# A change to a kernel

A Trainium2 kernel in raw Bass. Each change is traced through the code before it is run; then its result is given, and at the end why.

## The inputs

From the reference program:

~~~python
D_MODEL = 1024
BATCH = 1
SEQ = 512
DEPTH = 2
GRID_W = 64
CTX_LEN = 256
N_MIXERS = 4
N_MOD = 9
EPS = 1e-6
ROPE_BASE = 10000.0
Q_BLOCK = 128
NEG_INF = -1e30
D_FF = 2816
POOL_WINDOWS = (2, 4, 8, 16)
POOL_GROUPS = len(POOL_WINDOWS)
POOL_G = D_MODEL // POOL_GROUPS
DIFF_HEADS = 8
DIFF_DH = D_MODEL // (2 * DIFF_HEADS)
MLA_HEADS = 16
MLA_Q_RANK = 384
MLA_KV_RANK = 256
MLA_NOPE = 64
MLA_ROPE = 32
MLA_V = D_MODEL // MLA_HEADS
NA_HEADS = 16
NA_DH = D_MODEL // NA_HEADS
NA_KH = 8
NA_KW = 16
kernel_name = 'hybrid_interleaved_dit_ctx_prefix'
_drawn_inputs = setup_inputs
def setup_inputs(seed: int = 0) -> dict:
    key = jax.random.key(seed)
    ks = iter(jax.random.split(key, 40))
    D = D_MODEL
    def nrm(shape, s):
        return jax.random.normal(next(ks), shape, jnp.float32) * s
    def gain(shape):
        return 1.0 + nrm(shape, 0.05)
    nA, nB, nC, nD = (n_layers_of(m) for m in range(N_MIXERS))
    return {
        'x': nrm((BATCH, SEQ, D), 1.0),
        'c': nrm((BATCH, D), 1.0),
        'ctx': nrm((BATCH, CTX_LEN, D), 1.0),
        'c_ctx': nrm((D,), 1.0),
        'ada_w': nrm((DEPTH, D, N_MOD * D), 0.5 * D ** -0.5),
        'ada_b': nrm((DEPTH, N_MOD * D), 0.02),
        'norm_g': gain((DEPTH, 3, D)),
        'ffn_w_in': nrm((DEPTH, 2, D, 2 * D_FF), D ** -0.5),
        'ffn_w_out': nrm((DEPTH, 2, D_FF, D), D_FF ** -0.5),
        'pool_w': nrm((nA, POOL_GROUPS, POOL_G, POOL_G), POOL_G ** -0.5),
        'pool_b': nrm((nA, POOL_GROUPS, POOL_G), 0.02),
        'pool_scale': gain((nA, D)),
        'diff_w_qkv': nrm((nB, D, 3 * D), D ** -0.5),
        'diff_qk_g': gain((nB, 2, DIFF_DH)),
        'diff_lambda': nrm((nB, 4, DIFF_DH), 0.1),
        'diff_sub_g': gain((nB, 2 * DIFF_DH)),
        'diff_w_o': nrm((nB, D, D), D ** -0.5),
        'mla_w_dq': nrm((nC, D, MLA_Q_RANK), D ** -0.5),
        'mla_q_g': gain((nC, MLA_Q_RANK)),
        'mla_w_uq': nrm((nC, MLA_Q_RANK, MLA_HEADS * (MLA_NOPE + MLA_ROPE)), MLA_Q_RANK ** -0.5),
        'mla_w_dkv': nrm((nC, D, MLA_KV_RANK + MLA_ROPE), D ** -0.5),
        'mla_kv_g': gain((nC, MLA_KV_RANK)),
        'mla_w_ukv': nrm((nC, MLA_KV_RANK, MLA_HEADS * (MLA_NOPE + MLA_V)), MLA_KV_RANK ** -0.5),
        'mla_qk_g': gain((nC, 2, MLA_NOPE + MLA_ROPE)),
        'mla_w_o': nrm((nC, MLA_HEADS * MLA_V, D), (MLA_HEADS * MLA_V) ** -0.5),
        'na_w_qkv': nrm((nD, D, 3 * D), D ** -0.5),
        'na_qk_g': gain((nD, 2, NA_DH)),
        'na_rpb': nrm((nD, NA_HEADS, 2 * NA_KH - 1, 2 * NA_KW - 1), 0.5),
        'na_w_o': nrm((nD, D, D), D ** -0.5),
    }
def setup_inputs(seed=0):
    import zlib
    import numpy as np
    out = dict(_drawn_inputs(seed))
    spreads = {}
    factors = {'pool_b': 8.0,
     'pool_scale': 3.896,
     'diff_qk_g': 7.379,
     'diff_lambda': 3.151,
     'diff_sub_g': 5.537}
    for name, (base, spread) in spreads.items():
        noise = np.random.default_rng([zlib.crc32(name.encode()), seed]).standard_normal(out[name].shape)
        drawn = base * np.exp(spread * noise) if base else spread * noise
        out[name] = jnp.asarray(drawn.astype(out[name].dtype))
    for name, factor in factors.items():
        out[name] = (out[name] * factor).astype(out[name].dtype)
    return out
~~~

## The kernel

This version passes the check below. Parts that the changes do not touch are left out, as marked.

~~~python
from contextlib import ExitStack
import numpy as np
import concourse.bass as bass
from concourse import mybir
F32 = mybir.dt.float32
F32R = mybir.dt.float32r
BF16 = mybir.dt.bfloat16
ALU = mybir.AluOpType
ACT = mybir.ActivationFunctionType
AX = mybir.AxisListType
P = 128
D = 1024
DC = D // P
NL, NX = 512, 256
NT = NL + NX
GRID_W = 64
D_FF = 2816
FC = D_FF // P
# ... lines 19 to 25 stand in the diff
EPS = 1e-6
WINDOWS = (2, 4, 8, 16)
PAD = max(WINDOWS) // 2
HALO = PAD
BAND = P + 2 * HALO
HEADS = 8
DH = D // (2 * HEADS)
DV = 2 * DH
TT = NT // P
QT = NL // P
SECOND_SKIP = HEADS * NL + 4 * QT * DH + 2 * TT * NL + TT * DV + 4 * NT + 2 * NL + 2 * NT + TT * DV + TT * 3 * DV + NT
# ... lines 37 to 44 stand in the diff
HK = DC // 2
Q = HK * P
PAIR_BLK = FFN_PAIRS[0] + 1 + BLK_PAIRS[1]
PAIR_WO = PAIR_BLK + BLK_PAIRS[2]
PAIR_FFN = (0, FFN_PAIRS[0] + 1, PAIR_BLK, PAIR_WO + OUT_PAIRS)
# ... lines 50 to 53 left out
ADA_CH = 3
ADA_COLS = ADA_CH * P
ADA_N = MODC // ADA_CH
ADA_FIRST = 2 * DC // ADA_CH
GROUPS = DC // 2
# ... lines 59 to 65 stand in the diff
HALF_AT = {1: (0, 0), 2: (0, 1), 4: (1, 0), 5: (1, 1)}
FIRST_AT = {2: 0, 5: 1}
OTHER_AT = {3: 0, 6: 1}
LOAD_AT = {3: 1}
PARTS3 = 3
SUM_LAG = 2
def parts_of(k):
    return [(q, f0, kp, f0 + OUT_PAIRS * q, k not in BLKS and f0 + kp == FC) for q, (f0, kp) in enumerate(FFN_PARTS[k])]
# ... lines 74 to 78 left out
def ada_unit(k, n, layer):
    if layer == 1:
        return n + ADA_FIRST
    return n - ADA_L0 if k == 0 else n + sum(ADA_L1[:k])
def spans(k, before, start, end, lag=1):
# ... lines 84 to 89 left out
def build(nc, x, ctx_in, c, c_ctx, ada_w, ada_b, norm_g, w_in, w_out, pool_w, pool_b, pool_scale,
          w_qkv, qk_g, lam_p, sub_g, w_o, rope, edge, ident_in, out):
    stack = ExitStack()
    with stack:
        def sb(name, shape, dt=F32, on=stack):
            return on.enter_context(nc.sbuf_tensor(name, shape, dt))
        def sem(name):
            return stack.enter_context(nc.semaphore(name))
        xT = sb("xT", [P, DC, NT])
        late = ExitStack()
        ostage = sb("ostage", [P, QT, D], F32, late)
        late.close()
# ... lines 102 to 104 left out
        again = ExitStack()
        w_again = sb("w_again", [P, 2, KMAX * P], F32R, again)
        again.close()
# ... lines 108 to 137 left out
        ovar = sb("ovar", [P, QT])
        orms = sb("orms", [P, QT])
        edge_sb = sb("edge_sb", [P, len(WINDOWS), 4, PAD])
        ffn = ExitStack()
        a_hi = sb("a_hi", [P, FP, NT], F32R, ffn)
        a_lo = sb("a_lo", [P, FP, NT], F32R, ffn)
        ffn.close()
        blk = ExitStack()
        KP = BLK_PARTS[2][0][1]
        b_hi = sb("b_hi", [P, KP, NT], F32R, blk)
        b_lo = sb("b_lo", [P, KP, NT], F32R, blk)
        s_part = sb("s_part", [P, 5, HK, HN], F32R, blk)
        s_skip = sb("s_skip", [P, 2 * NT], F32, blk)
        s_last = sb("s_last", [P, HK, HN], F32R, blk)
# ... lines 152 to 156 left out
        blk.close()
        ahead = ExitStack()
# ... lines 159 to 162 left out
        ahead.close()
        head = ExitStack()
# ... lines 165 to 168 left out
        head.close()
        sums = ExitStack()
        sums_skip = sb("sums_skip", [P, 4 * NT], F32, sums)
        s4_f32 = sb("s4_f32", [P, HK, HN], F32, sums)
        sums_gap = sb("sums_gap", [P, 2 * NT], F32, sums)
        sum_f32 = sb("sum_f32", [P, 4, 2, HN], F32, sums)
        sums.close()
        setup = ExitStack()
# ... lines 177 to 181 left out
        setup.close()
        rounded = ExitStack()
        first_view = sb("first_view", [P, GROUPS, DC, 2, 2 * P], F32R, rounded)
        rounded.close()
        tokens_in = ExitStack()
        tokens_skip = sb("tokens_skip", [P, GROUPS // 2, DC, 2, 2 * P], F32, tokens_in)
        xstage = sb("xstage", [P, TT, D], F32, tokens_in)
        tokens_in.close()
        pool = ExitStack()
        usb = sb("usb", [P, 2, TT, 2 * P], F32, pool)
        pool.close()
        attn = ExitStack()
# ... lines 194 to 210 left out
        attn.close()
        second = ExitStack()
        second_skip = sb("second_skip", [P, SECOND_SKIP], F32, second)
        second_raw = sb("second_raw", [P, 2, DC // 2 * P], F32, second)
        second.close()
        rest = ExitStack()
        rest_skip = sb("rest_skip", [P, SECOND_SKIP], F32, rest)
        second_rest = sb("second_rest", [P, 2, DC // 2 * P], F32R, rest)
        rest.close()
        wo_late = ExitStack()
# ... lines 221 to 224 left out
        wo_late.close()
        over = ExitStack()
        stack.enter_context(over)
        a_hold = sb("a_hold", [P, 2 * FP * NT], F32, over)
        bands = ExitStack()
        band_ends = sb("band_ends", [P, 2, len(WINDOWS), P + HALO], F32, bands)
        edge_cols = sb("edge_cols", [P, 2, len(WINDOWS), PAD], F32, bands)
        bands.close()
        sil = sb("sil", [P, NT])
        prod = sb("prod", [P, NT])
        ada = ExitStack()
        ada_raw = sb("ada_raw", [P, 2, DC // 2, ADA_COLS], F32, ada)
        ada_acc = sb("ada_acc", [P, 2, ADA_COLS], F32, ada)
        ada.close()
        sq = sb("sq", [P, 2, NT])
# ... lines 240 to 242 left out
        wins = ExitStack()
        win = sb("win", [P, 1 + len(WINDOWS), HELD], F32, wins)
        wins.close()
        ada_parts = sb("ada_parts", [P, PARTS3, 2 * ADA_COLS], BF16)
        pu = stack.enter_context(nc.psum_tensor("pu", [P, 4, 512], F32))
        pv = stack.enter_context(nc.psum_tensor("pv", [P, 4, 512], F32))
        def ps(ch, s):
            return pu[:, ch, 0:NL] if s == 0 else pu[:, 2 + ch, 0:NX]
# ... lines 251 to 269 left out
        def norm_rope(engine, step, t):
            g = 0 if t < QT else 2
            v = qkv[:, t, g * DH:2 * DV].rearrange("p (g d) -> p g d", d=DH)
            step(engine.tensor_tensor(v, v, rr[:, row_slot(t), g:4].unsqueeze(2).broadcast_to((P, 4 - g, DH)), ALU.mult))
            if t >= QT:
                engine.tensor_tensor(v, v, gqk[:, g:4, :], ALU.mult).then_inc(k_ctx_ready, 1)
                return
            for w in range(2):
                c_ = qk_c[:, w * DV:(w + 1) * DV].rearrange("p (c d) -> p c d", d=DH)
                engine.tensor_tensor(c_, v[:, 2 * w:2 * w + 2, :], rope_g[:, w, t, 0:1, :].broadcast_to((P, 2, DH)), ALU.mult)
# ... lines 280 to 282 left out
                for b in range(2):
                    last = engine.tensor_tensor(o_[:, :, :, b, :], x_[:, :, :, 1 - b, :],
                                                sn[:, :, :, b, :].broadcast_to((P, 2, 2, DH // 4)), ALU.mult)
            step(last)
            engine.tensor_tensor(qkv[:, t, 0:2 * DV], qk_c[:], qk_s[:], ALU.add).then_inc(qk_ready, 1)
        def copy_out(engine, done, run, t):
            j0, j1 = OUT_RUNS[run]
            engine.wait_ge(ot_done, QT * run + t + 1)
            src, dst = pv[:, t, 0:(j1 - j0) * P], ostage[:, t, j0 * P:j1 * P]
            i = engine.activation(dst, src, ACT.Copy) if done is not o_late[0] else engine.tensor_copy(dst, src)
# ... lines 293 to 330 left out
        sq_ready = sem("sq_ready")
# ... lines 332 to 365 left out
        blk_done = sem("blk_done")
# ... lines 367 to 481 left out
        P1, P6, P2, P5, P7, P3, P4 = range(7)
# ... lines 483 to 501 left out
        def _(sp):
# ... lines 503 to 517 left out
            def load_granule(k, n, layer):
                src = ada_w[layer - 1].rearrange("(b k p) (u n) -> p b k u n", p=P, b=2, n=ADA_COLS)
                u = ada_unit(k, n, layer)
                for b in range(2):
                    sp.wait_ge(ada_half[b], ADA_BASE[k] + n + 1)
                    sp.dma_start(ada_raw[:, b], src[:, b, :, u, :]).then_inc(ada_in[b], 16)
# ... lines 524 to 657 left out
        def _(gp):
# ... lines 659 to 665 left out
            nc.gpsimd.tensor_tensor(sel[:], ident[0:4, 0:2], ident[0:4, 2:4], ALU.add).then_inc(cs4_ready, 1)
            def add(i, step, r, x0, x1):
                if adds_before(i) + step:
                    gp.wait_ge(sqa_step, adds_before(i) + step)
                nc.gpsimd.tensor_tensor(sqa[:, r], x0, x1, ALU.add).then_inc(sqa_step, 1)
            def sum_chunks(i, at={}):
                n = NORM_N[i]
                if i in WIDE:
                    for m in range(1, DC - 4):
                        gp.wait_ge(sq_ready, sq_before(i) + m + 1)
                        add(i, m - 1, slice(0, n), (sqa if m > 1 else sq[:, 0, :])[:, 0:n], sq[:, m % 2, 0:n])
                    for s_ in range(2):
                        r = seg(i, s_)
                        for m in range(DC - 4, DC - 1):
                            gp.wait_ge(sq_ready, sq_before(i) + 4 * s_ + m + 1)
                            add(i, 3 * s_ + m - 1, r, sqa[:, r], sq[:, m % 2, r])
                        inv_rms_tokens(i, s_)
                    return
                for m in range(1, DC - 2):
                    gp.wait_ge(sq_ready, sq_before(i) + m + 1)
                    add(i, m - 1, slice(0, n), (sqa if m > 1 else sq[:, 0, :])[:, 0:n], sq[:, m % 2, 0:n])
                    if m in at:
                        at[m]()
                for s_ in range(2):
                    r = seg(i, s_)
                    gp.wait_ge(sq_ready, sq_before(i) + DC - 1 + 2 * s_)
                    add(i, DC - 3 + s_, r, sqa[:, r], sq[:, 0, r])
                    inv_rms_tokens(i, s_)
            def sum_pooled():
                i = POOL_NORM
                for s_ in range(2):
                    r = SEG[s_]
                    for m in range(1, DC - 1):
                        gp.wait_ge(sq_ready, sq_before(i) + DC * s_ + m + 1)
                        add(i, 6 * s_ + m - 1, r, (sqa if m > 1 else sq[:, 0, :])[:, r], sq[:, m % 2, r])
                    inv_rms_tokens(i, s_)
            def build_windows():
# ... lines 703 to 706 left out
                nc.gpsimd.tensor_tensor(mid, mid, ident[:], ALU.add).then_inc(win_ready, 1)
                c0, c1 = 0, HELD
                for g in range(len(WINDOWS)):
# ... lines 710 to 712 left out
                    nc.gpsimd.tensor_tensor(win[:, g + 1, c0:c1], win[:, g, c0 + up:c1 + up],
                                            win[:, g, c0 - down:c1 - down], ALU.add).then_inc(win_ready, 1)
# ... lines 715 to 718 left out
            def granule_rests(k):
                rest = ada_acc[:].rearrange("p s n -> p (s n)")
# ... lines 721 to 737 left out
            for w in range(2):
                gain = gqk[:, 2 * w:2 * w + 1, :].broadcast_to((P, QT, DH))
                nc.gpsimd.tensor_tensor(rope_g[:, w, :, 0, :], rope_sb[:, :, 0, :], gain, ALU.mult).then_inc(rope_ready, 1)
                gain = gqk[:, 2 * w:2 * w + 1, :].rearrange("p t (a b d) -> p t a b d", a=2, b=2)
                for b in range(2):
                    nc.gpsimd.tensor_tensor(halves(rope_g[:, w, :, 1, :])[:, :, :, b, :],
                                            halves(rope_sb[:, :, 1, :])[:, :, :, b, :],
                                            gain[:, :, :, 1 - b, :].broadcast_to((P, QT, 2, DH // 4)),
                                            ALU.mult).then_inc(rope_ready, 1)
            gp.wait_ge(rope_ready, 6)
            def inv_rms(h, t):
# ... lines 749 to 751 left out
                nc.gpsimd.tensor_tensor(ss[:, row_slot(t), g], ss[:, row_slot(t), g], eps4[:, g], ALU.add).then_inc(rr_step, 1)
# ... lines 753 to 786 left out
        def _(act):
            def split_hi(ch, pair, k, after=None):
                act.wait_ge(raw_ready[ch], 16 * (pair + 1))
                act.wait_ge(unit_done[ch], pair + 1 if after is None else after)
                act.activation(w_hi[:, ch, 0:k * P], w_raw[:, ch, 0:k * P], ACT.Copy).then_inc(hi_ready[ch], 1)
            def first_part(k, n):
                c = ADA_BASE[k] + n
                act.wait_ge(ada_step, DC * (c + 1) + 1)
                act.wait_ge(ada_red, c + 1)
                act.activation(ada_parts[:, 0, :], ada_acc[:].rearrange("p s n -> p (s n)"), ACT.Copy).then_inc(part_ready, 1)
            def other_parts(k, n):
                for i in range(1, PARTS3):
                    act.wait_ge(rest_ready, 2 * (ADA_BASE[k] + n) + i)
                    act.activation(ada_parts[:, i, :], ada_acc[:].rearrange("p s n -> p (s n)"), ACT.Copy).then_inc(part_ready, 1)
            def silu_pair(pair, f, n, nxt, k, p, ada, hi_first=False, next_hi=None, to=a_hi):
# ... lines 802 to 804 left out
                if hi_first:
                    split_hi(0, pair + 1, nxt)
# ... lines 807 to 809 left out
                if not hi_first and nxt:
                    if next_hi:
                        next_hi(0)
                    else:
                        split_hi(0, pair + 1, nxt)
                if ada[0]:
                    first_part(k, p - 1)
                if next_hi:
                    next_hi(1)
                elif nxt:
                    split_hi(1, pair + 1, nxt)
# ... lines 821 to 839 left out
            def second_w_hi(i, j):
                if j in (3, 5):
                    split_hi(j // 2 - 1, tail_pair(i) + 2, DC, tail_pair(i) + 2)
            def wide_hi(i, m):
                for ch in range(2):
                    split_hi(ch, wide_pair(i, 0), wide_k(i), wide_pair(i, 0) if i == 5 else None)
# ... lines 846 to 880 left out
            def next_hi(i, ch):
                split_hi(ch, tail_pair(i) + 1, DC)
# ... lines 883 to 885 left out
            def ffn_act(k, nxt):
                n = FFN_N[k]
                for q, f0, kp, p0, last in parts_of(k):
# ... lines 889 to 897 left out
                        with act.Fori(lo, hi) as f:
                            silu_pair(b + f, f, n, DC, k, p + f, ada)
                    silu_pair(b + kp - 1, kp - 1, n, kp, k, p0 + kp - 1, [beside(k, p0 + kp - 1, lag) for lag in (1, SUM_LAG)])
                    squares = last and k < 3
                    def out_pair(m, nxt_, ada):
                        p = p0 + kp + m
                        if ada[1]:
                            other_parts(k, p - SUM_LAG)
                        for ch in range(2):
                            if nxt_:
                                split_hi(ch, PAIR_FFN[k] + p + 1, nxt_)
                            if ada[0] and ch == 0:
                                first_part(k, p - 1)
                        if squares:
                            square_out(FFN_NORM[k], PAIR_FFN[k] + p, m)
                    out_pair(0, kp, [beside(k, p0 + kp, lag) for lag in (1, SUM_LAG)])
                    for lo, hi, ada in spans(k, p0 + kp, 1, OUT_PAIRS - 1, (1, SUM_LAG)):
                        with act.Fori(lo, hi) as m:
                            out_pair(m, kp, ada)
                    if k == 3 and last:
                        for run in range(2):
                            for t in range(QT):
                                copy_out(act, o_early, run, t)
                    if squares:
                        tail_act(FFN_NORM[k])
                    else:
                        out_pair(OUT_PAIRS - 1, nxt if last else DC, [beside(k, p0 + kp + OUT_PAIRS - 1, lag) for lag in (1, SUM_LAG)])
                if k in BLKS:
                    block_act(k)
            def block_w_hi(g, p, free=None):
                if p in raw_of:
                    act.wait_ge(blk_in[raw_of[p]], 16 * (g + 1))
                else:
                    act.wait_ge(blk_t, 4 * g + sum_of[p] + 1)
                if free is None:
                    act.wait_ge(blk_done, 7 * g + p - 6)
                elif p != P3 and p != P4:
                    act.wait_ge(unit_done[0 if p < P5 else 1], free)
                act.activation(w_slot(w_hi, wx_hi, p), w_source[p], ACT.Copy).then_inc(blk_hi, 1)
            def block_ahead_hi(g, pair, ch):
                for p in ((P1, P6, P2), (P5, P7))[ch]:
                    block_w_hi(g, p, pair + 1)
            def block_silu(g, half):
                if half == 0:
                    act.wait_ge(blk_done, 7 * g + P2 + 1)
                    act.activation(sil[:, BLK_HALF[0]], pu[:, 0, 0:HN], ACT.Silu).then_inc(blk_sil, 1)
                else:
                    act.wait_ge(blk_u, 5 * g + C21 + 1)
                    act.activation(sil[:, BLK_HALF[1]], sil[:, BLK_HALF[1]], ACT.Silu).then_inc(blk_sil, 1)
# ... lines 947 to 950 left out
            def block_hold(g, which, bank, p):
                act.wait_ge(blk_done, 7 * g + p + 1)
                act.activation(p_held[:, which, :], bank[:, 0:HN], ACT.Copy).then_inc(blk_held, 1)
            def block_pair_act(g, f, first, nxt, sums=False):
                if not first:
                    block_act_hi(g - 1, f - 1, 0)
                block_w_hi(g, P3, 0 if first else None)
                if not first:
                    block_silu(g - 1, 1)
                block_hold(g, 0, pu[:, 0], P1)
                if sums:
                    act.wait_ge(blk_sum, 16 * sums)
                    act.activation(s_hi[S4], s4_f32[:], ACT.Copy).then_inc(blk_shi, 1)
# ... lines 964 to 986 stand in the diff
                else:
                    act.wait_ge(blk_done, 7 * g + P7 + 1)
                    split_hi(1, *nxt)
            def block_sums_hi(z, jj):
# ... lines 991 to 993 left out
            def block_act(k):
                p0, z = BLK_AT[k], BLKS.index(k)
                b, parts = PAIR_FFN[k] + p0, BLK_PARTS[k]
# ... lines 997 to 1002 left out
                for f0, kp, whole, g0 in parts:
# ... lines 1004 to 1009 left out
                    block_silu(g0 + n - 1, 1)
                    block_act_hi(g0 + n - 1, kp - 1, 1)
                    last = f0 + kp == FC
                    def out_pair(m, ahead=False):
                        for ch in range(2):
                            if ahead:
                                block_ahead_hi(g0 + n, pair + OUT_PAIRS, ch)
                            else:
                                split_hi(ch, pair + m + 1, kp)
# ... lines 1019 to 1157 left out
            def attn_act(h, do_a, do_b, do_c):
# ... lines 1159 to 1172 left out
                if do_a:
# ... lines 1174 to 1176 left out
                    elif h:
                        act.wait_ge(qkv_done, TT * HEADS)
                        for ch in range(2):
                            split_hi(ch, PAIR_WO, DC)
# ... lines 1181 to 1185 left out
                if not do_a:
# ... lines 1187 to 1190 left out
                    act.activation(ob[:], pu[:, 0, :], ACT.Square).then_inc(osq_ready, 1)
                if do_b:
                    act.wait_ge(pv_done, g + 1)
                    act.activation(oT[:, bass.ds(g, 1), :].rearrange("p o q -> p (o q)"), pu[:, 0, :],
# ... lines 1195 to 1275 left out
        def _(pe):
# ... lines 1277 to 1391 left out
            def turn_out(run):
                j0, j1 = OUT_RUNS[run]
                for ch in range(2):
                    pe.wait_ge(psum_used[ch], PAIRS - 1 + run)
                for t in range(QT):
                    if run:
                        pe.wait_ge(o_early, QT * (run - 1) + t + 1)
# ... lines 1399 to 1445 left out
            def block_pe(k):
# ... lines 1447 to 1451 left out
                def product(g, p):
# ... lines 1453 to 1460 left out
                    last.then_inc(blk_done, 1)
                def block_pair(g, pair=None, sums=0):
# ... lines 1463 to 1471 left out
                    if sums:
                        pe.wait_ge(blk_h, 7 * sums - 1)
# ... lines 1474 to 1483 left out
                    if sums:
                        pe.wait_ge(blk_h, 7 * sums)
# ... lines 1486 to 1629 left out
            def score(g, i):
# ... lines 1631 to 1636 left out
                for b in range(2):
                    ks = slice(b * KEYS, (b + 1) * KEYS)
                    for n, (q_, k_) in enumerate(((qT_hi, kT_hi), (qT_hi, kT_lo), (qT_lo, kT_hi))):
                        for c in range(2):
                            d = slice(c * DH, (c + 1) * DH)
                            last = pe.matmul(pu[:, 2 * c + b, 0:KEYS], q_[d, i * P:(i + 1) * P], k_[d, ks],
# ... lines 1643 to 1652 left out
            def values(g):
# ... lines 1654 to 1656 left out
                for k in range(TT):
                    for n, (v_, a_) in enumerate(((vs_hi, aT_hi), (vs_hi, aT_lo), (vs_lo, aT_hi))):
                        last = pe.matmul(pu[:, 0, :], v_[:, k, :], a_[:, k, :], start=(k == 0 and n == 0),
# ... lines 1660 to 1671 left out
            def out_sums(g):
                pe.wait_ge(osq_ready, g + 1)
                pe.wait_ge(exp_done, 2 * QT * (h_of(g) + 1) + 4)
                for t in range(QT):
                    last = pe.matmul(pu[:, 3, t:t + 1], ob[:, t * P:(t + 1) * P], ones[:, 0:1], start=True, stop=True)
# ... lines 1677 to 1679 left out
            def out_spread(g):
                pe.wait_ge(orms_ready, g + 1)
                for t in range(QT):
                    last = pe.matmul(pu[:, 2, t * P:(t + 1) * P], orms[:, t:t + 1].broadcast_to((P, P)), ident[:],
# ... lines 1684 to 1866 left out
        def _(dve):
# ... lines 1868 to 1873 left out
                dve.tensor_tensor(last_slot(i, w_lo, ch, k), last_slot(i, w_raw, ch, k), last_slot(i, w_hi, ch, k).bitcast(F32),
                                  ALU.subtract).then_inc(split_ready[ch], 1)
            def next_lo(ch, pair):
                dve.wait_ge(hi_ready[ch], pair + 1)
                dve.tensor_tensor(next_w_lo[:, ch, :], next_raw[:, ch, :], next_w_hi[:, ch, :].bitcast(F32),
                                  ALU.subtract).then_inc(split_ready[ch], 1)
            def half_granule(k, n, b):
                c = ADA_BASE[k] + n
                dve.wait_ge(ada_in[b], 16 * (c + 1))
                for i in range(DC // 2):
                    j = b * DC // 2 + i
                    if j == 0:
                        dve.wait_ge(part_ready, PARTS3 * c + 1)
                    dve.wait_ge(ada_step, DC * c + j + 1)
                    for s_ in range(2):
                        w = cs[:, s_ * DC + j:s_ * DC + j + 1]
                        if j == 0:
                            last = dve.tensor_scalar(ada_acc[:, s_, :], ada_raw[:, b, i, :], w, None, ALU.mult)
                        else:
                            last = dve.scalar_tensor_tensor(ada_acc[:, s_, :], ada_raw[:, b, i, :], w, ada_acc[:, s_, :],
                                                            ALU.mult, ALU.add)
                    last.then_inc(ada_step, 1)
                dve.wait_ge(ada_step, DC * c + (b + 1) * DC // 2 + 1)
                dve.sem_inc(ada_half[b], 1)
            def block_t(g, i):
                if i == T1:
                    dve.wait_ge(blk_in[0], 16 * (g + 1))
                    dve.wait_ge(blk_in[2], 16 * (g + 1))
                    x0, x1 = raw_quarter(UP, 0), raw_quarter(GATE, 0)
# ... lines 1903 to 1919 left out
            def block_w_lo(g, p):
# ... lines 1921 to 1925 left out
                if p == P1 or p == P3:
                    dve.wait_ge(blk_w, 7 * g + p + 1)
                    dve.sem_inc(blk_free[raw_of[p]], 1)
            def block_ahead_lo(g, ch):
                if ch == 0:
                    block_t(g, T1)
                    block_w_lo(g, P1)
                    block_t(g, T2)
                    block_w_lo(g, P6)
                    block_t(g, T3)
                    block_w_lo(g, P2)
                else:
                    block_w_lo(g, P5)
                    block_w_lo(g, P7)
            def block_u(g, o, p, bank, held, which):
                dve.wait_ge(blk_done, 7 * g + p + 1)
                if which is not None:
                    dve.wait_ge(blk_u, 5 * g + which + 1)
                dve.tensor_tensor(o, bank[:, 0:HN], held, ALU.add).then_inc(blk_u, 1)
            def block_c21(g):
                block_u(g, sil[:, BLK_HALF[1]], P4, pu[:, 3], u_held[:, 0], U2)
                dve.tensor_tensor(prod[:, BLK_HALF[1]], u_held[:, 1], p_held[:, 1], ALU.add).then_inc(blk_u, 1)
            def block_prod(g, half):
# ... lines 1949 to 1951 left out
                dve.tensor_tensor(prod[:, r], prod[:, r], sil[:, r], ALU.mult).then_inc(blk_prod, 1)
# ... lines 1953 to 1962 left out
            def block_pair_dve(g, f, count, first, nxt, sums=False):
# ... lines 1964 to 1968 left out
                if sums:
                    dve.wait_ge(blk_shi, 7 * sums)
                    dve.wait_ge(blk_sum, 16 * sums)
# ... lines 1972 to 1977 left out
                if nxt is None:
                    block_t(g + 1, T1)
                    block_w_lo(g + 1, P1)
                    block_t(g + 1, T2)
                dve.wait_ge(blk_held, 2 * g + 1)
                block_u(g, u_held[:, 0], P6, pu[:, 1], p_held[:, 0], None)
                if nxt is None:
                    block_w_lo(g + 1, P6)
                    block_t(g + 1, T3)
                    block_w_lo(g + 1, P2)
                    block_w_lo(g + 1, P5)
                else:
                    split_lo(0, *nxt)
                block_u(g, u_held[:, 1], P7, pu[:, 3], u_held[:, 0], U2)
                if nxt is None:
                    block_w_lo(g + 1, P7)
                else:
                    split_lo(1, *nxt)
                block_u(g, prod[:, BLK_HALF[0]], P3, pu[:, 2], u_held[:, 0], U2)
                block_prod(g, 0)
            def block_sums(k, jj):
# ... lines 1999 to 2001 left out
                def whole(o, j, half):
                    r = slice(j, j + 2), BLK_HALF[half]
                    link(dve.tensor_tensor(o, h_hi[:, r[0], r[1]].bitcast(F32), h_lo[:, r[0], r[1]].bitcast(F32), ALU.add))
# ... lines 2005 to 2013 left out
                link(dve.tensor_tensor(f[S1], f[S1], f[S3], ALU.add))
# ... lines 2015 to 2024 left out
            def block_dve(k):
                p0, gk, parts = BLK_AT[k], 2 * (k % 2), BLK_PARTS[k]
# ... lines 2027 to 2066 left out
            def mul_pair(k, pair, count, f, n, nxt, granule=None, next_lo=None, to=(a_hi, a_lo)):
                if granule is not None:
                    half_granule(k, granule, 0)
                if next_lo:
                    next_lo(0)
                elif nxt:
                    split_lo(0, pair + 1, nxt)
                if granule is not None:
                    half_granule(k, granule, 1)
# ... lines 2076 to 2078 left out
                for s in range(2 if n == NT else 1):
                    last = dve.tensor_tensor(prod[:, SEG[s]], ps(1, s), sil[:, SEG[s]], ALU.mult)
# ... lines 2081 to 2083 left out
                elif nxt:
                    split_lo(1, pair + 1, nxt)
# ... lines 2086 to 2088 left out
            def add_out(ch, pair, m, gk, n, banks=ps):
                dve.wait_ge(unit_done[ch], pair + 2)
                for s in range(2 if n == NT else 1):
                    last = dve.scalar_tensor_tensor(xT[:, m, SEG[s]], banks(ch, s), gate[:, gk, s, m],
                                                    xT[:, m, SEG[s]], ALU.mult, ALU.add)
                last.then_inc(psum_used[ch], 1)
            def ffn_dve(k, nxt):
                n, gk = FFN_N[k], 2 * (k % 2)
                for q, f0, kp, p0, last in parts_of(k):
                    b = PAIR_FFN[k] + p0
                    a_ = k * FC + f0
                    for lo, hi, ada in spans(k, p0, 0, kp - 1):
                        if k == 3 and q == 0 and lo in HALF_AT:
                            half_granule(3, *HALF_AT[lo])
# ... lines 2103 to 2106 left out
                    if k == 0 and q == 0:
# ... lines 2108 to 2111 left out
                        dve.tensor_tensor(lam_sb[:, 0::2, :], lam_sb[:, 0::2, :], lam_sb[:, 1::2, :], ALU.mult).then_inc(lam_step, 1)
                        dve.wait_ge(lam_step, 1)
                        dve.tensor_reduce(lam_s[:, 0:2], lam_sb[:, 0::2, :], AX.X, ALU.add).then_inc(lam_step, 1)
# ... lines 2115 to 2121 left out
                    if last and k < 3:
                        continue
                    ada = beside(k, p0 + kp + OUT_PAIRS - 1)
                    out_pair(k, p0, kp, b, OUT_PAIRS - 1, [slice(DC - 2 + ch, DC - 1 + ch) for ch in range(2)], gk, n,
                             nxt if last else DC, ada)
                if k in BLKS:
                    block_dve(k)
            def out_pair(k, p0, kp, b, m, chunks, gk, n, nxt, ada):
                if ada:
                    half_granule(k, p0 + kp + m - 1, 0)
                    half_granule(k, p0 + kp + m - 1, 1)
                for ch in range(2):
                    add_out(ch, b + kp + m, chunks[ch], gk, n)
                    if nxt:
                        split_lo(ch, b + kp + m + 1, nxt)
            def tail_chunk(i, s_, ch):
                n, pair, r, m = TAILS.index(i), tail_pair(i), seg(i, s_), DC - 2 + ch
                gk, gs = (0, 2, 0, 1)[n], mod_seg(i, s_)
                if s_ == 0:
# ... lines 2141 to 2143 left out
                dve.scalar_tensor_tensor(xT[:, m, r], tail_bank(i, ch, s_), gate[:, gk, gs, m:m + 1], xT[:, m, r], ALU.mult,
                                         ALU.add).then_inc(tail_add if s_ == 0 else psum_used[ch], 1)
            def wide_chunk(i, s_, c):
# ... lines 2147 to 2151 left out
                dve.scalar_tensor_tensor(xT[:, m, r], wide_bank(i, c, s_), gate[:, gk, gs, m:m + 1], xT[:, m, r], ALU.mult,
                                         ALU.add).then_inc(psum_used[c % 2] if s_ else tail_add, 1)
# ... lines 2154 to 2162 left out
            def norm_rms(i, s_):
# ... lines 2164 to 2166 left out
                dve.tensor_scalar(var[:, 0, t0:t1], sum_cols(s_)[:, t0:t1], 1.0 / D, EPS, ALU.mult, ALU.add).then_inc(var_part, 1)
                dve.wait_ge(var_part, n)
                dve.scalar_tensor_tensor(var[:, 1, t0:t1], sum_cols(s_)[:, TT + t0:TT + t1], 1.0 / D, var[:, 0, t0:t1], ALU.mult,
                                         ALU.add).then_inc(var_ready, 1)
            def norm_scale(i, s_, j):
# ... lines 2172 to 2176 left out
                dve.scalar_tensor_tensor(xn[:, j % 2, r], xT[:, j, r], amul[:, k, ms, j:j + 1], pv[:, s_, 0:r.stop - r.start],
                                         ALU.mult, ALU.mult).then_inc(xn_ready[s_], 1)
            def norm_lo(i, s_, j):
                r, ms, sh = seg(i, s_), mod_seg(i, s_), 3 * NORM_K[i] * DC + j
                dve.wait_ge(hhi_ready[s_], DC * i + j + 1)
                dve.scalar_tensor_tensor(h_lo[:, j, r], xn[:, j % 2, r], mod[:, ms, sh:sh + 1], h_hi[:, j, r].bitcast(F32),
                                         ALU.add, ALU.subtract).then_inc(h_ready[s_], 1)
# ... lines 2184 to 2197 left out
            def first_mods(g):
                dve.wait_ge(first_done, g + 1)
                for m in range(2):
                    c0, at = DC * m + 2 * g, first_at(m, 0)
                    last = dve.tensor_tensor(mod[:, :, c0:c0 + 2],
                                             pv[:, 3, at:at + 2 * P].rearrange("p (c n) -> p n c", c=2)[:, 0:2, :],
                                             par[:, 0:1, c0:c0 + 2].broadcast_to((P, 2, 2)), ALU.add)
# ... lines 2205 to 2207 left out
                dve.scalar_tensor_tensor(amul[:, 0, :, 2 * g:2 * g + 2], mod[:, :, DC + 2 * g:DC + 2 * g + 2], 1.0,
                                         par[:, 0:1, c0:c0 + 2].broadcast_to((P, 2, 2)), ALU.add, ALU.mult).then_inc(first_mod, 1)
                dve.wait_ge(first_mod, 2 * g + 2)
            def add_group(g, s_):
                dve.wait_ge(y_done, 4 * s_ + g + 1)
                for o in range(2):
                    m = 2 * g + o
                    dve.wait_ge(bias_ready[s_], m + 1)
                    dve.scalar_tensor_tensor(xT[:, m, SEG[s_]], y_bank(g, o, s_), pscl[:, s_, m:m + 1], xT[:, m, SEG[s_]],
                                             ALU.mult, ALU.add).then_inc(pt_ready, 1)
            def make_bands():
                dve.wait_ge(win_ready, 2 + len(WINDOWS))
                dve.wait_ge(act_ready, FC + 1)
                for e_, at in ((0, 2 * HALO), (1, 2 * HALO + P - PAD)):
                    last = dve.tensor_tensor(edge_cols[:, e_], win[:, 1:, at:at + PAD], edge_sb[:, :, e_, :], ALU.mult)
                mod_link(last)
                for g, w in enumerate(WINDOWS):
                    for e_, c0, p0 in ((0, 2 * HALO, 0), (1, HALO, P)):
                        c1 = c0 + P + HALO
                        dve.scalar_tensor_tensor(band_ends[:, e_, g], win[:, 0, c0:c1], -float(w), win[:, g + 1, c0:c1],
                                                 ALU.mult, ALU.add).then_inc(mod_step, 1)
# ... lines 2229 to 2231 left out
                        dve.scalar_tensor_tensor(band_ends[:, e_, g, p0:p0 + PAD], cols, -float(w), edge_cols[:, e_, g],
                                                 ALU.mult, ALU.add)
                    dve.scalar_tensor_tensor(win[:, g + 1, HALO:HALO + BAND], win[:, 0, HALO:HALO + BAND], -float(w),
                                             win[:, g + 1, HALO:HALO + BAND], ALU.mult, ALU.add).then_inc(band_ready, 1)
# ... lines 2236 to 2256 left out
            def add_bias(L, c0, c1, to=mod):
                for s_ in range(2):
                    last = dve.tensor_tensor(to[:, s_, c0:c1], pv[:, 2, ADA_COL[L] + 2 * c0 + s_:ADA_COL[L] + 2 * c1:2], par[:, L, c0:c1], ALU.add)
# ... lines 2260 to 2262 left out
            def gates(L, ks):
                for s_ in range(2):
                    for k in ks:
                        last = dve.tensor_scalar(gate[:, k, s_, :], mod[:, s_, (3 * k + 2) * DC:(3 * k + 3) * DC],
                                                 1.0 if k == 1 else 0.5, None, ALU.mult)
                return last
            def scales(L, ks):
                for s_ in range(2):
                    for k in ks:
                        last = dve.scalar_tensor_tensor(amul[:, k, s_, :], mod[:, s_, (3 * k + 1) * DC:(3 * k + 2) * DC], 1.0,
                                                        par[:, L, C_NORM_G + k * DC:C_NORM_G + (k + 1) * DC], ALU.add, ALU.mult)
# ... lines 2274 to 2279 left out
            def second_mods():
                for s_ in range(2):
                    last = dve.tensor_copy(mod[:, s_, 0:ADA_CH * ADA_L1[0]], lam_sb[:, s_, 0:ADA_CH * ADA_L1[0]])
                mod_link(last)
                add_bias(1, ADA_CH * ADA_L1[0], MODC - ADA_CH * ADA_L1[3])
                mod_link(scales(1, (0, 1, 2)))
                mod_link(gates(1, (0, 1)))
            def sum_squares(h, t):
# ... lines 2288 to 2292 left out
                dve.tensor_reduce(ss[:, row_slot(t), g:4], qk_sq[:, t % 2, g * DH:2 * DV].rearrange("p (g d) -> p g d", d=DH),
                                  AX.X, ALU.add).then_inc(ss_ready, 1)
            def row_max(step, g, i):
                for c in range(2):
# ... lines 2297 to 2300 left out
                    dve.tensor_scalar(nm[:, i % 2, c:c + 1], mx[:, c:c + 1], -DH ** -0.5, None, ALU.mult).then_inc(nm_ready, 1)
# ... lines 2302 to 2307 left out
            def combine(step, g, i):
# ... lines 2309 to 2311 left out
                step(dve.scalar_tensor_tensor(rz[:, 1:2], zz[:, i, 0:1], rz[:, 0:1], nlam[:], ALU.mult, ALU.mult))
                dve.wait_ge(ta_done, 2 * n + 1)
                dve.scalar_tensor_tensor(a[:], e[:, i % 2, 1, :], rz[:, 1:2], e[:, i % 2, 0, :], ALU.mult,
                                         ALU.add).then_inc(a_ready, 1)
# ... lines 2316 to 2321 left out
            def out_var(g):
                dve.wait_ge(ostat_done, g + 1)
                dve.scalar_tensor_tensor(ovar[:], pu[:, 3, 0:QT], 1.0 / DV, ez[:], ALU.mult, ALU.add).then_inc(ovar_ready, 1)
            def keep_eps(step, g, held):
# ... lines 2326 to 2328 left out
                step(dve.scalar_tensor_tensor(ez[:], z0, EPS, z0, ALU.mult, ALU.mult))
            def out_norm(g):
                dve.wait_ge(ors_done, g + 2)
                o = oT[:, bass.ds(g, 1), :].rearrange("p o q -> p (o q)")
                dve.scalar_tensor_tensor(o, o, subg[:], pu[:, 2, :], ALU.mult, ALU.mult).then_inc(on_ready, 1)
# ... lines 2334 to 2409 left out
            def token_vars(s_):
                t0, t1 = tiles(0, s_)
                dve.wait_ge(x_squares, t1)
                dve.tensor_scalar(var[:, 1, t0:t1], var[:, 0, t0:t1], 1.0 / D, EPS, ALU.mult, ALU.add).then_inc(var_ready, 1)
# ... lines 2414 to 2471 left out
            dve.tensor_scalar(nlam[:], nlam[:], -LAM_INIT, None, ALU.add).then_inc(lam_step, 1)
# ... lines 2473 to 2531 left out
~~~

## The check

Each version is built for the chip and then run in the instruction-level simulator with its race detector on. The run must end, and the outputs must be finite and agree with the reference within bounds. A version can fail by a data race, a semaphore race, a deadlock, NaN or inf, wrong values, a read of memory that it has not written, or a refusal by the build. The simulator fills memory that was never written with NaN and refuses most reads of bytes that still belong to an earlier tile.

## Change 1, to the kernel above

~~~diff
--- before.py
+++ after.py
@@ -19,7 +19,7 @@
 PARTS = 2
 FP = FC // PARTS
 OUT_PAIRS = DC // 2
-FFN_PARTS = {0: ((0, 8), (8, 7), (15, 7)), 1: ((0, 7),), 3: ((0, FP), (FP, FP))}
+FFN_PARTS = {0: ((0, FP), (FP, FP)), 1: ((0, 10),), 3: ((0, FP), (FP, FP))}
 FFN_PAIRS = {k: sum(kp + OUT_PAIRS for _, kp in parts) for k, parts in FFN_PARTS.items()}
 N_MOD = 9
 MODC = N_MOD * DC
@@ -37,8 +37,8 @@
 LAM_INIT = 0.8 - 0.6 * float(np.exp(-0.3 * 1))
 BLKS = (1, 2)
 BLK_WHOLE = 3
-BLK_PARTS = {1: ((7, 6, 3, 0), (13, 4, 0, 3), (17, 5, 0, 7)),
-             2: ((0, 6, 3, 12), (6, 6, 0, 15), (12, 5, 0, 21), (17, 5, 0, 26))}
+BLK_PARTS = {1: ((10, 6, 3, 0), (16, 6, 0, 3)),
+             2: ((0, 6, 3, 9), (6, 6, 0, 12), (12, 5, 0, 18), (17, 5, 0, 23))}
 BLK_AT = {1: FFN_PAIRS[1], 2: 0}
 BLK_PAIRS = {k: BLK_AT[k] + BLK_WHOLE + OUT_PAIRS * len(BLK_PARTS[k]) for k in BLKS}
 HN = NT // 2
@@ -59,7 +59,7 @@
 GATE_FIRST = 2 * DC
 GATE_COUNT = FFN_PARTS[0][0][1] - 2
 ADA_L0 = ADA_N - ADA_FIRST
-ADA_L1 = (11, 11, 0, 2)
+ADA_L1 = (8, 14, 0, 2)
 ADA_COUNT = (ADA_L0 + ADA_L1[0],) + ADA_L1[1:]
 ADA_BASE = tuple(sum(ADA_COUNT[:k]) for k in range(4))
 ADA_COL = (0, 2 * P)
@@ -964,23 +964,16 @@
                 block_w_hi(g, P4, 0 if first else None)
                 if not first:
                     block_act_hi(g - 1, f - 1, 1)
-                if sums:
+                if nxt is None:
                     block_w_hi(g + 1, P1)
-                    block_silu(g, 0)
-                    block_hold(g, 1, pu[:, 2], P5)
                     block_w_hi(g + 1, P6)
+                else:
+                    act.wait_ge(blk_done, 7 * g + P6 + 1)
+                    split_hi(0, *nxt)
+                block_silu(g, 0)
+                if nxt is None:
                     block_w_hi(g + 1, P2)
-                else:
-                    if nxt is None:
-                        block_w_hi(g + 1, P1)
-                        block_w_hi(g + 1, P6)
-                    else:
-                        act.wait_ge(blk_done, 7 * g + P6 + 1)
-                        split_hi(0, *nxt)
-                    block_silu(g, 0)
-                    if nxt is None:
-                        block_w_hi(g + 1, P2)
-                    block_hold(g, 1, pu[:, 2], P5)
+                block_hold(g, 1, pu[:, 2], P5)
                 if nxt is None:
                     block_w_hi(g + 1, P5)
                     block_w_hi(g + 1, P7)
~~~

### Trace

1. The hunks in order.
   - Hunk 1 changes `FFN_PARTS[0]` from 8, 7, 7 to 11, 11 and `FFN_PARTS[1]` from 7 to 10. It touches `a_hi`, `a_lo`, `FFN_PAIRS` and every `PAIR_*` base.
   - Hunk 2 changes `BLK_PARTS[1]` to two parts and shifts the group bases of `BLK_PARTS[2]` by -3. It touches `b_hi`, `b_lo` and the `blk_*` counts.
   - Hunk 3 changes `ADA_L1` from (11, 11, 0, 2) to (8, 14, 0, 2). It touches the `ada_*` counts and the columns copied to `lam_sb`. `GATE_COUNT` follows from hunk 1.
   - Hunk 4 drops the `if sums:` branch of `block_pair_act`, which reorders the activations for `w_hi`, `sil` and `p_held`.

2. Coverage of the hidden chunks. For k=0, (0,11) and (11,11) cover 22 = `FC`. For k=1, the ordinary part covers 0..9, and the blocks (10,6) and (16,6) cover 10..15 and 16..21. `last = f0 + kp == FC` is true for (16,6), since 16+6 = 22. For k=2 the parts are unchanged and cover 6+6+5+5 = 22.

3. Group bases. A part has `kp - whole` block groups. k=1 has 6-3 = 3 groups at 0..2 and 6 at 3..8, so k=2 must begin at 9. Its bases are 9, then 9+3 = 12, then 18, then 23, as written. Waits such as `7 * g + p + 1` therefore meet consecutive g with no gap. The old total was 31 groups; the new one is 28.

4. Pair bases. `FFN_PAIRS[0]` = 22 + 2·4 = 30, and `FFN_PAIRS[1]` = 10 + 4 = 14. `BLK_PAIRS[1]` = 14 + 3 + 8 = 25. `PAIR_BLK` = 30 + 1 + 25 = 56, and `PAIR_WO` = 56 + 0 + 3 + 16 = 75. All are expressions over the tables, and `b = PAIR_FFN[k] + p0` uses them. `parts_of(0)` gives p0 = 0 and p0 = 11 + 4·1 = 15, so the second part runs pairs 15..25 and out pairs 26..29, ending at 30.

5. Do eleven chunks fit `a_hi`? `FP = 11`, so chunks 0..10 are in bounds, and k=3 already writes (0, FP). The out weight is `kp * P` = 11 columns of 128 in `w_hi`, the width k=3 already demands. `KMAX` is defined in omitted lines, but it must hold k=3's 11. For the blocks, `KP = BLK_PARTS[2][0][1]` = 6, and the new (16,6) needs 6.

6. What shares the newly used bytes in k=0? Each chunk is 768·4 = 3072 bytes. Relative to the common base, `a_hi` chunks 8..10 take 24576..33792 and `a_lo` chunks 8..10 take 58368..67584. `first_view` spans 0..65536 and `xstage` 32768..57344. The last bytes of `first_view` belong to group 3. `first_mods(g)` has `dve.wait_ge(first_done, g + 1)`, so the last scales of norm 0, those of group 3, follow the last read of group 3. FFN 0 needs all the normalized tokens, the last of which come after those scales, so the overwrite is ordered. The `setup`, `head` and `ahead` tensors are left out and stay unproved.

7. The same question for k=1. `a_lo` with 10 chunks ends at 33792 + 30720 = 64512. `s_part` spans 36864..67584; its slots 3 and 4 begin at 55296 and 61440. The old seven chunks ended exactly at 55296, so these slots were free of `a` before and now are not. Likewise `a_hi` now reaches 30720, inside `sum_f32` at 24576..36864. Could sums be written while PE still reads `a`? In `ffn_dve` the last `out_pair` of the ordinary part calls `add_out`, which starts with `dve.wait_ge(unit_done[ch], pair + 2)`, and only then comes `block_dve(k)`. The sums made there follow the last PE read. Old slot 3 of `sum_f32`, at 33792, was already `a_lo` chunk 0, so that ordering was already being used. The rounding to `s_part` takes those sums as input. The overlap closes on the printed order.

8. `b` tail of k=1. The last part now uses all six chunks, `b_hi` 0..18432 and `b_lo` 18432..36864. `s_part` begins at 36864, so nothing in `blk` is overlapped. Whether an omitted tail buffer borrows chunk 5 cannot be read.

9. Ada units. `ADA_L0` = 24 - 5 = 19. `ADA_L1` sums to 24. `ADA_COUNT` = (27, 14, 0, 2) and `ADA_BASE` = (0, 27, 41, 41). `ada_unit` gives k=0 layer 1 units 0..7, k=1 units 8..21 and k=3 units 22..23. Every unit is made once.

10. Do 27 units finish in 30 pairs? DVE makes unit p-1; ACT runs `first_part(k, p - 1)` and `other_parts(k, p - SUM_LAG)`. Unit 26 is reduced at p=27 and its rests are taken at p=28. With k=0 the last out pair, p=29, is the tail, where `if last and k < 3: continue` skips the granule work. So 28 is exactly the last pair available to ACT. Old: unit 29 at 30 and 31, tail at 33, one pair more slack. On a further PE lag the omitted PE loops would have to decide; at the shown lags it fits.

11. k=1 had 11 units for 11 ordinary pairs and now has 14 for 14. The remaining unit and lagged rests fall into the three whole pairs 14..16 as they fell into 11..13. `s_last` overlays the `ada` area, and its write happens in the second and third of those whole pairs. The relation is unchanged.

12. Gates. `GATE_COUNT` = 11 - 2 = 9. At p=10, the last pair of the first part, ACT takes the rests of unit 8, so units 0..8 are split before the first out pair at p=11. The first gate needs columns 16..23, which relative units 0..2 supply from column 15. In `second_mods` the copy is 3·8 = 24 columns and `add_bias(1, 24, 66)` takes the rest; 24 is inside the former 33, so `lam_sb` is large enough.

13. Hunk 4, with `sums`. The old branch issued P1, silu, hold, P6, P2. The new order is P1, P6, silu, P2, hold, if `nxt is None`. The old branch always prepared g+1, and the first part has three groups, so the first group is expected to have `nxt` None. The `blk_hi` order P1, P6, P2, P5, P7 is unchanged, so `7 * g + p + 1` waits keep their meaning.

14. Can moving P6 before silu deadlock? With P6 = 1, its hi waits `blk_done` 7g + 2 and T2 of g+1. On DVE `block_w_lo(g + 1, P1)` precedes `block_t(g + 1, T2)`; that needs only hi P1, which ACT issues first. P2's hi waits `blk_in`; P7's waits T3, which on DVE follows `block_u(..., P6, ...)` and `block_w_lo(g + 1, P6)`. Those need `blk_held` 2g+1, set by `block_hold(g, 0, ...)` earlier on ACT, and hi P6, also earlier. No DVE step up to T3 needs hold 1 or silu of g. S4's rounding precedes all the moved lines, and DVE waits `blk_shi` 7·sums before T1, so PE's `blk_h` 7·sums depends on nothing moved. No cycle is found.

15. Can the new order race? `block_w_hi` waits `blk_done` 7(g+1)+p-6, so its slot's earlier product is done. `block_silu` and `block_hold` keep their own waits. The ScalarE queue is strict FIFO as the Trainium skill states on the PSUM page, and no removed line carried a wait that does not remain.

16. Forecast. No fault follows from the printed lines. The riskiest new access is the k=1 ordinary part reaching into `s_part` slots 3 and 4, closed by `dve.wait_ge(unit_done[ch], pair + 2)` ahead of `block_dve(k)`. The residual risk is in omitted overlays and the tighter ada tail of k=0. A pass is expected.

Verdict before the run: it passes the check (chance of passing: 66 in 100).

### Result

The version failed with a data race.

~~~text
RaceCondition: Single-core race (core 0)
WRITE(sq) without proper synchronization with prior op WRITE(ada_raw) that updates ada_in0 to 432, but this WRITE only waited on ada_in0 >= 416. The prior op is SDMA packets on HWDGE queue of SP (qSPDynamicHW) engines 0,1,2,3,4,5,6,7,8,9,10,11,12,13,14,15 (#129 on engine 0).
Prior Instruction I-288 :  SP DMACopy out=[dt.float32@ada_raw_set:[[3072, 128], [384, 4], [1, 384]], R64[SP_bcreg0_lo:SP_bcreg0_hi]] in=[dt.float32@in_ada_w_set:R[SP_tmp_286][[9216, 128], [1179648, 4], [1, 384]], R64[SP_bcreg0_lo:SP_bcreg0_hi]] queue=qSPDynamicHW mode=Copy oob_is_err=True cce_op=AluOpType.bypass single_packet=False ant_dge_precooked=True  update:S[ada_in0]+=16
Current Instruction I-2080 : ACT Activation wait:S[psum_used0]>=28 out=[dt.float32@sq_set:[[1536, 128], [1, 768]]] in=[dt.float32@xT_set:[[6144, 128], [1, 768]], 0, 1, 0] func=ActivationFunctionType.Square  update:S[sq_ready]++1
~~~

## Trying a fix

`sq` is allocated after `ada.close()`, so its 6144 bytes are `ada_raw[:, 0]`. The value 432 is 16·27: the load of granule 26. The Square reads `xT` chunk 0 into `sq[:, 0]`, for the last part's first out pair, p = 26. Its own wait, `psum_used0` >= 28, follows DVE's `add_out` there, before which `half_granule` took granule 25 and waited 416 = 16·26. SP may already load granule 26. Formerly p = 30 took granule 29, the last of 30. `ADA_L1[0]` = 8 leaves 27 granules where hunk 1's 30 pairs allow 26. Layer 1 may give k=0 only seven. k=3 cannot take another: column 63 is needed by `scales(1, (0, 1, 2))`. So k=1 takes 15, and needs 15 ordinary pairs, hence 11 chunks, to keep the old one-per-pair relation.

~~~diff
--- before.py
+++ after.py
@@ -20,5 +20,5 @@
 FP = FC // PARTS
 OUT_PAIRS = DC // 2
-FFN_PARTS = {0: ((0, FP), (FP, FP)), 1: ((0, 10),), 3: ((0, FP), (FP, FP))}
+FFN_PARTS = {0: ((0, FP), (FP, FP)), 1: ((0, FP),), 3: ((0, FP), (FP, FP))}
 FFN_PAIRS = {k: sum(kp + OUT_PAIRS for _, kp in parts) for k, parts in FFN_PARTS.items()}
 N_MOD = 9
@@ -38,6 +38,6 @@
 BLKS = (1, 2)
 BLK_WHOLE = 3
-BLK_PARTS = {1: ((10, 6, 3, 0), (16, 6, 0, 3)),
-             2: ((0, 6, 3, 9), (6, 6, 0, 12), (12, 5, 0, 18), (17, 5, 0, 23))}
+BLK_PARTS = {1: ((11, 6, 3, 0), (17, 5, 0, 3)),
+             2: ((0, 6, 3, 8), (6, 6, 0, 11), (12, 5, 0, 17), (17, 5, 0, 22))}
 BLK_AT = {1: FFN_PAIRS[1], 2: 0}
 BLK_PAIRS = {k: BLK_AT[k] + BLK_WHOLE + OUT_PAIRS * len(BLK_PARTS[k]) for k in BLKS}
@@ -60,5 +60,5 @@
 GATE_COUNT = FFN_PARTS[0][0][1] - 2
 ADA_L0 = ADA_N - ADA_FIRST
-ADA_L1 = (8, 14, 0, 2)
+ADA_L1 = (7, 15, 0, 2)
 ADA_COUNT = (ADA_L0 + ADA_L1[0],) + ADA_L1[1:]
 ADA_BASE = tuple(sum(ADA_COUNT[:k]) for k in range(4))
~~~

k=0 now has 19 + 7 = 26 granules, so DVE has waited for the last load before the first square. The layer-1 counts still sum to 24. k=1 covers 11 + 6 + 5 = 22 chunks in 3 + 5 = 8 block groups, so k=2 starts at 8. The new risk is `a_lo` reaching 67584, over all of `s_part`, with the same ordering by `unit_done`. Left-out overlays of `a_hold`, or a second fault hidden by the first, remain possible. Chance of passing: 72 in 100.

The patched version passed the check.

The run confirms that 26 granules in k=0 leave the first squares free of the load. The patched version was not run on a chip. The patch cures the fault by moving the last read ahead of that write, with no wait added. It gives up one k=0 granule and turns a k=1 block chunk into an ordinary one. That k=1 needs 15 ordinary pairs was a guess at left-out lines; no run tested 15 granules with ten chunks.

## Why change 1 failed

The rule is in the code: with the waits as they stand, the `ada_raw[:, 0]` half of every k=0 granule must be read by the first out pair of the last part, ahead of its `add_out`, because `square_out` starts there at m=0. It comes from `sq = sb("sq", [P, 2, NT])` being allocated right after `ada.close()`. Before the change, the last granule was reduced in that very pair, ahead of its `add_out`, so the squares' wait on `psum_used` covered it with no pair to spare.

A chip could be harmed too (not run): squares may overwrite weights still to be read, or the DMA may overwrite squares. Nothing orders the two.

The trace in hindsight. Step 10 went wrong in its conclusion: "at the shown lags it fits." Its pairs 27 and 28 for unit 26 are right, but it tested only whether ACT still had a pair for the work. It assumed that the granule's memory stayed its own until the tail.

The printed `ada.close()` followed by `sq = sb(...)`, and `if squares:` with `square_out(...)` in `out_pair` from m=0, show that the limit is pair 26. The body of `square_out` is left out; the message shows that its Square writes `sq`. Step 10's "one pair more slack" for the old counts was measured against the tail; against the first out pair the old version had none.

Step 11 did consider memory shared with the ada area, for `s_last`, but not `sq`; it also asserted when `s_last` is written without a printed line. Step 16 called the tail a residual risk but ranked the `s_part` overlap above it, and its "No fault follows from the printed lines" is false. The patched version widens that overlap to all of `s_part` and passes. The other counts, such as pair bases 56 and 75, recount correctly.

To carry over. When a change moves units of streamed work against a fixed schedule, find which later buffer is allocated over the stream's staging area and check that the last unit is read before that buffer's first write, besides checking that all units fit.
